# A change to a kernel

A Trainium2 kernel in raw Bass. Each change is traced through the code before it is run; then its result is given, and at the end why.

## The inputs

From the reference program:

~~~python
D_MODEL = 1024
BATCH = 1
SEQ = 128
DEPTH = 2
DEC_BATCH = 1
DEC_SEQ = 256
PAST_LEN = 128
GRID_W = 64
N_MIXERS = 2
N_SSD_LAYERS = (DEPTH + 1) // 2
N_GDN_LAYERS = DEPTH // 2
SSD_D_INNER = 2 * D_MODEL
SSD_HEADDIM = 64
SSD_HEADS = SSD_D_INNER // SSD_HEADDIM
SSD_GROUPS = 8
SSD_STATE = 128
SSD_CONV = 3
SSD_CHUNK = 128
SSD_XBC = SSD_D_INNER + 2 * SSD_GROUPS * SSD_STATE
SSD_IN = SSD_D_INNER + SSD_XBC + 2 * SSD_HEADS
GDN_K_HEADS = 8
GDN_V_HEADS = 16
GDN_HEAD_K = 128
GDN_HEAD_V = 128
GDN_QK = GDN_K_HEADS * GDN_HEAD_K
GDN_V = GDN_V_HEADS * GDN_HEAD_V
GDN_QKV = 2 * GDN_QK + GDN_V
GDN_CONV = 3
GDN_CHUNK = 64
GDN_IN = GDN_QKV + GDN_V + 4 * GDN_V_HEADS
D_FF = 2816
FFN_CONV = 3
DEEPNORM_ALPHA = (2.0 * DEPTH) ** 0.25
DEEPNORM_BETA = (8.0 * DEPTH) ** -0.25
LN_EPS = 1e-5
RMS_EPS = 1e-6
kernel_name = 'bidir_ssd_gdn_prefix_dit_step'
~~~

The reference program's inputs, by name, type and shape:

~~~text
x_prompt: float32 [1, 128, 1024]
x_sample: float32 [1, 256, 1024]
state_ssd_fwd: float32 [1, 1, 32, 64, 128]
state_ssd_bwd: float32 [1, 1, 32, 64, 128]
state_gdn_fwd: float32 [1, 1, 16, 128, 128]
state_gdn_bwd: float32 [1, 1, 16, 128, 128]
c: float32 [1, 1024]
c_ctx: float32 [1024]
w_ada: float32 [2, 1024, 6144]
b_ada: float32 [2, 6144]
ln_g: float32 [2, 2, 1024]
ln_b: float32 [2, 2, 1024]
ssd_w_in: float32 [1, 1024, 6208]
ssd_conv_w: float32 [1, 3, 4096]
ssd_conv_b: float32 [1, 4096]
ssd_dt_bias: float32 [1, 2, 32]
ssd_a_log: float32 [1, 2, 32]
ssd_d: float32 [1, 32]
ssd_norm_w: float32 [1, 2048]
ssd_w_out: float32 [1, 2048, 1024]
gdn_w_in: float32 [1, 1024, 6208]
gdn_conv_w: float32 [1, 3, 4096]
gdn_dt_bias: float32 [1, 2, 16]
gdn_a_log: float32 [1, 2, 16]
gdn_norm_w: float32 [1, 128]
gdn_w_out: float32 [1, 2048, 1024]
ffn_w_up: float32 [2, 1024, 5632]
ffn_conv_w: float32 [2, 3, 3, 2816]
ffn_conv_b: float32 [2, 2816]
ffn_w_down: float32 [2, 2816, 1024]
~~~

## The kernel

This version passes the check below. Parts that the changes do not touch are left out, as marked.

~~~python
from contextlib import ExitStack
import concourse.bass as bass
from concourse import mybir
F32 = mybir.dt.float32
F32R = mybir.dt.float32r
BF16 = mybir.dt.bfloat16
ALU = mybir.AluOpType
ACT = mybir.ActivationFunctionType
AX_X = mybir.AxisListType.X
P = 128
DEPTH = 2
D = 1024
DT = D // P
TOK = 384
# ... lines 15 to 18 left out
N_IN = 49
CONV_T = 32
# ... lines 21 to 25 left out
KT_IN = DT
KT_DOWN = FF_T // 2
ADA_T = 6 * DT
# ... lines 29 to 31 left out
SSD_H, SSD_P, SSD_G = 32, 64, 8
GDN_H, GDN_KH = 16, 8
LEVELS = 7
RAW = 4
ADA_1 = 2 * DT
SPL = 2
VEC = {}
_at = 0
for _name, _n in (("b_ada", 2 * 48), ("ln_g", 2 * 2 * DT), ("ln_b", 2 * 2 * DT), ("conv_w", 2 * CONV_T * 3),
                  ("conv_b", 2 * CONV_T), ("dt_bias", 2), ("a_log", 2), ("d_skip", 16), ("ssd_norm", 16),
# ... lines 42 to 46 left out
class Idx:
    def __init__(self, base, i=None, step=0):
        self.base, self.i, self.step = base, i, step
    def __mul__(self, n):
        return Idx(self.base * n, self.i, self.step * n)
    def __add__(self, n):
        return Idx(self.base + n, self.i, self.step)
    @property
    def val(self):
        return self.base if self.i is None else self.i * self.step + self.base
    def mod(self, m):
        assert self.i is None or self.step % m == 0
        return self.base % m
    def div(self, m):
        assert self.i is None or self.step % m == 0
        return Idx(self.base // m, self.i, self.step // m)
def steps(eng, lo, hi, body):
    n = (hi - lo) // 4
    if n > 1:
        with eng.Fori(0, n) as i:
            for k in range(4):
                body(Idx(lo + k, i, 4))
        lo += 4 * n
    for k in range(lo, hi):
        body(Idx(k))
class Phase:
    def __init__(self, name, kind, n, kt, src, raw0, own0):
        self.name, self.kind, self.n, self.kt, self.src = name, kind, n, kt, src
        self.raw0, self.own0 = raw0, own0
def trunk(nc, io):
    ctx = ExitStack()
    with ctx:
        def sem(name):
            return ctx.enter_context(nc.semaphore(name))
# ... lines 81 to 87 left out
        def put(name, shape, dt, at=None):
            where = top[0] if at is None else at
            if at is None:
# ... lines 91 to 96 left out
        ada = put("ada", [P, 2, 48, 2], F32)
        raw = put("raw", [P, RAW, KT_DOWN * P], F32)
        xr = put("xr", [P, DT, TOK], F32)
        ZW = 2 * ADA_1 - 2
# ... lines 101 to 105 left out
        whi = put("whi", [P, SPL, KT_DOWN * P], F32R)
        wlo = put("wlo", [P, SPL, KT_DOWN * P], F32R)
# ... lines 108 to 114 left out
        proj = put("proj", [P, 48, TOK], F32, at=proj0)
        conv_out = proj[:, 0:CONV_T, :]
        gate = proj[:, CONV_T:48, :]
# ... lines 118 to 127 left out
            a, b = VEC[name]
            return vec[:, a:b]
        eps = v("eps")
        ident, ones = mask("ident"), mask("ones")
        cond = v("cond").rearrange("p (k c) -> p k c", c=2)
# ... lines 133 to 142 stand in the diff
                ("gdn_out", "split", N_OUT, KT_IN, io["w_out"][1]),
                ("up1", "split", 2 * FF_T, KT_IN, io["w_up"][1]), ("down1", "split", N_DOWN, KT_DOWN, io["w_down"][1])):
            order.append(Phase(name, kind, n, kt, src, raw_n, own_n[kind]))
            raw_n += n
            own_n[kind] += n
        phase = {p.name: p for p in order}
        consts_in, x_in = sem("consts_in"), sem("x_in")
        raw_in = [sem(f"raw_in{s}") for s in range(RAW)]
        ada_used = sem("ada_used")
        hi_ready = sem("hi_ready")
        lo_ready = sem("lo_ready")
        blk_done = sem("blk_done")
# ... lines 155 to 161 left out
        conv_silu = sem("conv_silu")
        gate_done = sem("gate_done")
# ... lines 164 to 174 left out
        dt_abs, dt_exp, dt_one, dt_ln, dt_rows, dt_tr, dt_tok, dt_cum, dt_dec, dt_last, dt_ch = (
            sem(x) for x in ("dt_abs", "dt_exp", "dt_one", "dt_ln", "dt_rows", "dt_tr", "dt_tok", "dt_cum", "dt_dec",
                             "dt_last", "dt_ch"))
        out_done = sem("out_done")
        def used(b):
# ... lines 180 to 197 stand in the diff
            act.wait_ge(blk_done, (s + 1).val)
            act.activation(whi[:, s.mod(SPL), 0:p.kt * P], raw[:, b.mod(RAW), 0:p.kt * P], ACT.Copy).then_inc(hi_ready, 1)
        def split_lo(pool, p):
            def one(j):
                b, s = j + p.raw0, j + p.own0
                pool.wait_ge(hi_ready, (s + 1).val)
                pool.tensor_tensor(wlo[:, s.mod(SPL), 0:p.kt * P], raw[:, b.mod(RAW), 0:p.kt * P],
                                   whi[:, s.mod(SPL), 0:p.kt * P].bitcast(F32), ALU.subtract).then_inc(lo_ready, 1)
            steps(pool, 0, p.n, one)
        def multiply(pe, p, lo, hi, q, rhi, rlo, free, free0, banks):
            pe.sem_inc(free, banks)
            def one(j):
                s, t, half = j + p.own0, j.div(q), j.base % q
                pe.wait_ge(lo_ready, (s + 1).val)
                if half == 0:
                    pe.wait_ge(free, (t + (free0 + 1 - lo)).val)
                out = ps[:, t.mod(banks), 0:TOK]
                for k in range(p.kt):
                    a = whi[:, s.mod(SPL), k * P:(k + 1) * P]
                    b = wlo[:, s.mod(SPL), k * P:(k + 1) * P]
                    r = half * p.kt + k
                    pe.matmul(out, a, rhi[:, r, :], start=(r == 0), stop=False)
                    pe.matmul(out, a, rlo[:, r, :], start=False, stop=False)
                    mm = pe.matmul(out, b, rhi[:, r, :], start=False, stop=(r == q * p.kt - 1))
                mm.then_inc(blk_done, 1)
            steps(pe, lo, hi, one)
        def tile_done(eng, p, t, q=1):
            eng.wait_ge(blk_done, ((t + 1) * q + (p.own0 + SPL)).val)
        def staggered(eng, p, split, runs):
            for k in range(2):
                split(Idx(k))
            for lo, hi, evacuate in runs:
# ... lines 230 to 233 left out
                if ahead > lo:
                    steps(eng, lo, ahead, both)
                for k in range(max(lo, ahead), hi):
                    evacuate(Idx(k))
# ... lines 238 to 240 left out
        ada_flat = ada[:, :, :, :].rearrange("p l n c -> p (l n) c")
        arow = put("arow", [P, P], F32)
        def ada_block(pe, b, bank, k, n):
            pe.wait_ge(raw_in[b.mod(RAW)], ((b.div(RAW) + 1) * 16).val)
            for t in range(DT):
                mm = pe.matmul(ps[0:2 * n, bank, 0:P], scond[:, t, ZW - 2 * k:ZW - 2 * k + 2 * n],
                               raw[:, b.mod(RAW), t * P:(t + 1) * P],
                               start=(k == 0 and t == 0), stop=(k == n - 1 and t == DT - 1))
            mm.then_inc(ada_used, 1)
        def ada_columns(pe, n, bank):
            pe.matmul(ps[:, bank, 0:2 * n], arow[0:2 * n, :], ident[0:2 * n, 0:2 * n], start=True, stop=True).then_inc(ada_tr, 1)
        def ada_bias(dve, bank, first, n):
            return dve.tensor_tensor(ada_flat[:, bass.ds(first, n), :],
                                     ps[:, bank, 0:2 * n].rearrange("p (n c) -> p n c", c=2),
                                     v("b_ada")[:, bass.ds(first, n)].unsqueeze(2).to_broadcast([P, n, 2]), ALU.add)
        def ada_scale(dve, lay, part):
            w = ada[:, lay, part * DT:(part + 1) * DT, :]
            return dve.tensor_scalar(w, w, 1.0, None, ALU.add)
        def ada_first_pe(pe):
            pe.wait_ge(cond_silu, 1)
            for j in range(ADA_1):
                ada_block(pe, Idx(j), 5, j, ADA_1)
            pe.wait_ge(ada_row, 1)
            ada_columns(pe, ADA_1, 5)
        def ada_rows(act, bank, n):
            act.activation(arow[0:2 * n, :], ps[0:2 * n, bank, 0:P], ACT.Copy).then_inc(ada_row, 1)
        def ada_first_act(act):
            act.wait_ge(ada_used, ADA_1)
            ada_rows(act, 5, ADA_1)
        def ada_first_dve(dve):
            dve.wait_ge(ada_tr, 1)
            ada_bias(dve, 5, 0, ADA_1).then_inc(ada_ready, 1)
            dve.wait_ge(ada_ready, 1)
            ada_scale(dve, 0, 1).then_inc(ada_ready, 1)
        ADA_STEPS = 2 + SSD_G + 3
        SEQS = ((0, P, 0), (P, TOK, 1))
        def modulate_hi(act, m):
            lay, part = m // 2, 3 * (m % 2)
            act.wait_ge(ada_ready, ADA_STEPS if m else 2)
            for t in range(DT):
                act.wait_ge(ln_x, DT * (m - 1) + t + 1) if m else (act.wait_ge(x_in, 16) if t == 0 else None)
                for a, b, c in SEQS:
                    i = act.activation(hhi[:, t, a:b], xr[:, t, a:b], ACT.Identity,
                                       bias=ada[:, lay, part * DT + t, c:c + 1],
                                       scale=ada[:, lay, (part + 1) * DT + t, c:c + 1])
                i.then_inc(h_hi, 1)
        def modulate_lo(dve, m):
            lay, part = m // 2, 3 * (m % 2)
            dve.wait_ge(ada_ready, ADA_STEPS if m else 2)
            for t in range(DT):
                dve.wait_ge(ln_x, DT * (m - 1) + t + 1) if m else (dve.wait_ge(x_in, 16) if t == 0 else None)
                for a, b, c in SEQS:
                    i = dve.tensor_scalar(hmod[:, t, a:b], xr[:, t, a:b], ada[:, lay, (part + 1) * DT + t, c:c + 1],
# ... lines 294 to 336 left out
        def in_act(act, lay):
# ... lines 338 to 340 left out
            def conv_centre(t):
                tile_done(act, p, t)
                act.wait_ge(conv_silu, (t + (32 * lay + 1)).val)
                act.activation(evac[:, t.mod(2), :], ps[:, t.mod(4), 0:TOK], ACT.Identity,
                               bias=cb[:, bass.ds(t.val, 1)], scale=cw[:, t.val, 1:2]).then_inc(centre, 1)
            def silu(t):
                act.wait_ge(conv_done, (t + (36 * lay + 4 + 1)).val)
                act.activation(proj[:, t.val, :], evac[:, t.mod(2), :], ACT.Silu).then_inc(conv_silu, 1)
# ... lines 349 to 351 left out
            def gate_tile(t):
                tile_done(act, p, t)
                act.activation(proj[:, t.val, :], ps[:, t.mod(4), 0:TOK], ACT.Silu).then_inc(gate_done, 1)
# ... lines 355 to 406 left out
        def up_act(act, lay):
# ... lines 408 to 410 left out
            def tile_centre(j):
# ... lines 412 to 414 left out
                act.activation(evac[:, t.mod(2), :], ps[:, j.mod(4), 0:TOK], ACT.Identity,
                               bias=fb[:, bass.ds(t.val, 1)], scale=fw[:, t.val, 4:5]).then_inc(f_centre, 1)
# ... lines 417 to 498 left out
        def decay_dve(dve, lay):
# ... lines 500 to 505 left out
            tile_done(dve, phase[("ssd_in", "gdn_in")[lay]], Idx(48))
# ... lines 507 to 531 left out
            if lay == 0:
                dve.tensor_tensor(wdt, dec_s[:, :, 64:128], tok_s[:, 0], ALU.mult).then_inc(dt_last, 1)
            else:
                dve.tensor_tensor(bec, dec_g[:, :, 0:32], tok_g[:, :, 32:64], ALU.mult).then_inc(dt_last, 1)
# ... lines 536 to 557 left out
        stg = tmp("stg", [P, 2, 4, TOK])
        s0 = tmp("s0", [P, 2, 2, 256])
# ... lines 560 to 571 left out
        st_sb = tmp("st_sb", [P, 2, 512])
        ADA_G = (2 * ADA_T - ADA_1) // SSD_G
        s_stg = [sem(f"s_stg{k}") for k in range(2)]
        s_out = [sem(f"s_out{k}") for k in range(2)]
        (s_a, s_xtok, s_gm, s_r, s_seg, s_exp, s_ge, s_xw, s_st, s_dec, s_new, s_stout, s_xdt, s_mm, s_yc, s_y,
         s_yt, s_vt, s_v) = (sem(x) for x in (
             "s_a", "s_xtok", "s_gm", "s_r", "s_seg", "s_exp", "s_ge", "s_xw", "s_st", "s_dec", "s_new", "s_stout",
             "s_xdt", "s_mm", "s_yc", "s_y", "s_yt", "s_vt", "s_v"))
        s_it = sem("s_it")
        def groups(eng, body):
            with eng.Fori(0, SSD_G // 2) as i:
                for b in range(2):
                    body(Idx(b, i, 2), lambda c, b=b, i=i: Idx(3 * b + c, i, 6), b)
        def tokens(c):
            return slice(c * P, (c + 1) * P)
        def heads(ap, n):
# ... lines 588 to 607 stand in the diff
                    act.wait_ge(s_a, (u(c) + 1).val)
                    act.wait_ge(s_xdt, (u(c) + 1).val)
                    act.wait_ge(s_st, (u(c) + 1).val)
                    act.activation(xtok[:, b, c, :], ps[:, c, 0:TOK], ACT.Copy).then_inc(s_xtok, 1)
                act.wait_ge(s_st, (u(0) + 7).val)
                act.wait_ge(s_out[b], (g.div(2) * 16 + 16).val)
                act.activation(st_sb[:, b, :], ps[:, 7, :], ACT.Copy).then_inc(s_stout, 1)
                for c in range(NCH):
# ... lines 616 to 633 stand in the diff
            pool.wait_ge(blk_done, phase["ssd_in"].own0 + N_IN + SPL)
            def group(g, u, b):
                def dt_a(c, d):
                    return tok_s[:, 1, c, bass.ds((g * 4 + 32 * d).val, 4)]
                def segments(c):
                    pool.wait_ge(s_seg, (u(c) + 1).val)
                    m = ("le", "ge")
                    for d in range(2):
                        i = pool.tensor_tensor(h4(seg_r[:, u(c).mod(2), d, :]),
                                               mask(m[d]).unsqueeze(1).to_broadcast([P, 4, P]), heads(dt_a(c, d), P), ALU.mult)
                    i.then_inc(s_r, 1)
                def x_dt(c):
                    pool.wait_ge(s_xtok, (u(c) + 4).val)
                    pool.wait_ge(s_mm, (u(c) + 1).val)
                    for d in range(2):
                        i = pool.tensor_tensor(h4(xdt[:, u(c).mod(2), d, :]), h4(xtok[:, b, c, 0:256]),
                                               heads(tok_s[:, 0, c, bass.ds((g * 4 + 32 * d).val, 4)], SSD_P), ALU.mult)
                    i.then_inc(s_xdt, 1)
                def weighted(c, d, k):
                    return pool.tensor_tensor(h4(xw[:, b, k, :]), h4(xtok[:, b, c, 0:256]),
                                              heads(wdt[:, c, bass.ds((g * 4 + 32 * d).val, 4)], SSD_P), ALU.mult)
                segments(0)
                for c in range(NCH):
                    pool.wait_ge(s_xtok, (u(c) + 4).val)
                    pool.wait_ge(s_st, (u(c) + 1).val)
                    if c == CTX:
                        weighted(c, 0, 0)
                    i = weighted(c, (1, 0, 1)[c], c + 1)
                    i.then_inc(s_xw, 1)
                pool.wait_ge(s_stg[b], (g.div(2) * 64 + 64).val)
                for d in range(2):
                    pool.wait_ge(s_new, (g * 2 + (d + 1)).val)
                    pool.tensor_tensor(h4(sdec[:, b, d, :]), h4(s0[:, b, d, :]),
                                       heads(dec_s[:, 1 + d, bass.ds((g * 4 + (128 + 32 * d)).val, 4)], SSD_P),
                                       ALU.mult).then_inc(s_dec, 1)
                x_dt(0)
                segments(1)
                x_dt(1)
                segments(2)
                x_dt(2)
            groups(pool, group)
        def ssd_pe(pe):
            for s, n in ((s_seg, 2), (s_mm, 2), (s_st, 6), (s_yt, 2)):
                pe.sem_inc(s, n)
            def group(g, u, b):
                pe.wait_ge(s_stg[b], (g.div(2) * 64 + 64).val)
                for c in range(NCH):
                    pe.wait_ge(s_xtok, (u(c) + 1).val)
                    pe.wait_ge(s_gm, (u(c) + 1).val)
                    for k in range(3):
                        pe.transpose(ps[:, c, k * P:(k + 1) * P], stg[:, b, k, tokens(c)], ident)
                    pe.matmul(ps[:, c, 3 * P:4 * P], stg[:, b, 2, tokens(c)], stg[:, b, 3, tokens(c)],
# ... lines 686 to 692 left out
                def outputs(c):
                    y = 5 + u(c).mod(2)
                    pe.wait_ge(s_v, (u(c) + 1).val)
# ... lines 696 to 698 left out
                    if c != CTX:
                        pe.wait_ge(s_new, (g * 2 + 6).val)
                        f, w = (s0[:, b, 0, :], s1[:, b, 1, :]) if c == LAT1 else (s1[:, b, 0, :], s0[:, b, 1, :])
                        pe.matmul(ps[:, 4, 0:256], stg[:, b, 3, tokens(c)], f, start=True, stop=True)
                        pe.matmul(ps[:, 4, 256:512], stg[:, b, 3, tokens(c)], w, start=True, stop=True)
# ... lines 704 to 711 left out
                        i = pe.transpose(ps[:, 5 + u(c).mod(2), 256 + k * P:256 + (k + 1) * P],
                                         ytok[:, u(c).mod(2), k * P:(k + 1) * P], ident)
                    i.then_inc(s_yt, 1)
                def ada_blocks(lo, hi):
                    if lo == 0:
# ... lines 717 to 723 stand in the diff
                for c in range(NCH):
                    pe.wait_ge(s_xw, (u(c) + 1).val)
                    if c == CTX:
                        pe.wait_ge(s_new, (g * 2 + 4).val)
                    if c == LAT1:
                        pe.wait_ge(s_stout, (g + 1).val)
# ... lines 730 to 747 left out
                ada_columns(pe, ADA_G, 3)
            groups(pe, group)
        def ssd_dve(dve):
            zg, dskip = gate, v("d_skip")
            def group(g, u, b):
# ... lines 753 to 765 left out
                def combine(c):
# ... lines 767 to 775 left out
                    for d in range(2):
                        i = dve.tensor_tensor(h4(inter[:, d * 256:(d + 1) * 256]), h4(ps[:, 4, d * 256:(d + 1) * 256]),
                                              heads(dec_s[:, c, bass.ds((g * 4 + 32 * d).val, 4)], SSD_P), ALU.mult)
# ... lines 779 to 783 left out
                def gated_out(c):
                    dve.wait_ge(s_yt, (u(c) + 3).val)
                    dve.wait_ge(s_v, (u(c) + 1).val)
                    for k in range(2):
                        i = dve.scalar_tensor_tensor(vtmp[:, u(c).mod(2), k, :], stg[:, b, k, tokens(c)], dskip[:, bass.ds((g * 2 + k).val, 1)],
# ... lines 789 to 791 left out
                    z = zg[:, bass.ds((g * 2).val, 2), tokens(c)]
                    dve.tensor_tensor(z, z, vtmp[:, u(c).mod(2)], ALU.mult).then_inc(s_v, 1)
# ... lines 794 to 808 left out
                ada_bias(dve, 3, (g * ADA_G + ADA_1).val, ADA_G).then_inc(ada_ready, 1)
            dve.wait_ge(gate_done, 20)
            groups(dve, group)
            dve.wait_ge(ada_ready, 2 + SSD_G)
            for lay, part in ((0, 4), (1, 1), (1, 4)):
                ada_scale(dve, lay, part).then_inc(ada_ready, 1)
        def rms_act(act):
# ... lines 816 to 819 left out
            act.wait_ge(s_v, 2 + 3 * SSD_G)
# ... lines 821 to 828 left out
        def mixer_hi(act, lay):
            def one(t):
                if lay == 0:
                    act.wait_ge(y_scaled, (t + 1).val)
                act.activation(yhi[:, t.val, :], gate[:, t.val, :], ACT.Copy).then_inc(y_hi, 1)
            steps(act, 0, 16, one)
        def mixer_lo(dve, lay):
# ... lines 836 to 841 left out
            def one(t):
                if lay == 0:
                    dve.scalar_tensor_tensor(gate[:, t.val, :], gate[:, t.val, :], nw[:, bass.ds(t.val, 1)], rstd,
                                             ALU.mult, ALU.mult).then_inc(y_scaled, 1)
# ... lines 846 to 855 left out
        l_sq, l_mm, l_std, l_inv, l_done = (sem(x) for x in ("l_sq", "l_mm", "l_std", "l_inv", "l_done"))
        def l2_act(act):
            def square(t):
                act.wait_ge(l_mm, (t + 1).val)
                act.activation(evac[:, t.mod(2) + 6, :], proj[:, t.val, :], ACT.Square).then_inc(l_sq, 1)
# ... lines 861 to 868 left out
            act.wait_ge(conv_silu, 2 + 2 * CONV_T)
            square(Idx(0))
            for lo, hi, f in ((0, 8, q_root), (8, 15, k_root)):
# ... lines 872 to 874 left out
                steps(act, lo, hi, both)
            k_root(Idx(15))
        def l2_pe(pe):
            pe.sem_inc(l_mm, 2)
            def one(t):
                pe.wait_ge(l_sq, (t + 1).val)
                pe.wait_ge(l_std, (t + 1).val)
                pe.matmul(ps[:, 4 + t.mod(2), 0:TOK], ones, evac[:, t.mod(2) + 6, :], start=True, stop=True).then_inc(l_mm, 1)
            steps(pe, 0, 16, one)
        def l2_dve(dve):
            def one(t):
                dve.wait_ge(l_std, (t + 3).val)
                dve.wait_ge(l_done, (t + 1).val)
                dve.reciprocal(evac[:, t.mod(2) + 2, :], evac[:, t.mod(2) + 4, :]).then_inc(l_inv, 1)
                dve.wait_ge(l_inv, (t + 3).val)
                dve.tensor_tensor(proj[:, t.val, :], proj[:, t.val, :], evac[:, t.mod(2) + 2, :], ALU.mult).then_inc(l_done, 1)
            steps(dve, 0, 16, one)
        st[0] = scratch0
        stq = tmp("stq", [P, 4, TOK])
# ... lines 894 to 905 left out
        stv = put("stv", [P, 4, TOK], F32, at=O_at)
# ... lines 907 to 914 left out
        S0 = put("S0", [P, 2, 512], F32, at=V_at)
# ... lines 916 to 918 left out
        (g_r, g_kkq, g_kk, g_seg, g_e, g_et, g_vt, g_vtok, g_ke, g_n, g_qk, g_off, g_w1, g_u0, g_t0, g_rst, g_v1, g_ut,
         g_u, g_t, g_bv, g_kt, g_ktok, g_tr, g_ks, g_rr, g_vn, g_vd, g_st, g_sd, g_s1, g_so, g_om, g_ss, g_rs, g_on,
         g_yt, g_v, g_c, g_sum, g_sq, g_stg, g_s0, g_sout, lev_in, lev_ready) = (sem(x) for x in (
             "g_r g_kkq g_kk g_seg g_e g_et g_vt g_vtok g_ke g_n g_qk g_off g_w1 g_u0 g_t0 g_rst g_v1 g_ut g_u g_t g_bv "
             "g_kt g_ktok g_tr g_ks g_rr g_vn g_vd g_st g_sd g_s1 g_so g_om g_ss g_rs g_on g_yt g_v g_c g_sum g_sq g_stg g_s0 "
             "g_sout lev_in lev_ready").split())
# ... lines 925 to 927 left out
        SLOT = (2, 3, 0, 1, 0, 1)
        def turns(eng, body):
            with eng.Fori(0, HG) as i:
                body(i, lambda k, n: Idx(k, i, n))
        class Chain:
            def __init__(self, eng, s, i, per_turn):
                self.eng, self.s, self.i, self.per, self.n = eng, s, i, per_turn, 0
            def __call__(self, ins):
                self.n += 1
                ins.then_inc(self.s, 1)
                self.eng.wait_ge(self.s, self.i * self.per + self.n)
# ... lines 939 to 942 left out
        def col(t, c, first, d, i):
            return t[:, c, bass.ds(i * 4 + (first + GDN_H * d), 4)]
        def half(ap, l, odd):
            return ap.rearrange("p n (b t s) -> p n b t s", t=2, s=1 << l)[:, :, :, odd, :]
        def half1(ap, l, odd):
# ... lines 948 to 963 stand in the diff
                    act.wait_ge(g_n, (u + 1).val)
                    act.wait_ge(g_et, (u + 1).val)
                    act.activation(ge[:, :], ps[:, 7, :], ACT.Exp).then_inc(g_e, 1)
                    act.wait_ge(g_vt, (u + 1).val)
                    act.activation(vtok[:, c, :], ps[:, 2 * c + 1, :], ACT.Copy).then_inc(g_vtok, 1)
                for l in range(1, LEVELS):
                    for c in range(NCH):
                        act.wait_ge(g_ut, at(3 * (l - 1) + c + 1, 18).val)
                        for d in range(2):
                            a = act.activation(half(U[:, c, 4 * d:4 * d + 4, :], l, 1 - d),
                                               packed(ps[:, 2 * c + 1, 256 * d:256 * d + 256], l), ACT.Copy)
                        a.then_inc(g_u, 1)
                        if l < LEVELS - 1:
                            for d in range(2):
# ... lines 978 to 984 stand in the diff
                act.activation(ktok[:, 2, :], ps[:, 7, 0:256], ACT.Copy).then_inc(g_ktok, 1)
                def solved(q):
                    act.wait_ge(g_tr, at(q + 1, 6).val)
                    act.activation(vn[:, q, :], ps[:, (0, 1, 4, 5, 4, 5)[q], :], ACT.Copy).then_inc(g_vn, 1)
                def state_out(q):
                    act.wait_ge(g_st, at(q + 1, 4).val)
                    act.activation(rhs[:, SLOT[q], :], ps[:, 6 + q, :], ACT.Copy).then_inc(g_so, 1)
                for q in range(4):
# ... lines 993 to 1001 stand in the diff
            act.wait_ge(g_v, 1 + 3 * HG)
            act.wait_ge(g_sout, 16 + 32 * HG)
        def gdn_pool(pool):
            pool.wait_ge(lev_ready, 1)
            def turn(i, at):
                pool.wait_ge(g_stg, at(48, 48).val)
                pool.wait_ge(g_vn, at(1, 6).val)
                for c in range(NCH):
                    pool.wait_ge(g_seg, at(c + 1, 3).val)
                    for d, m in enumerate(("gt", "lt")):
                        a = pool.tensor_tensor(h4(gr[:, d, :]), mask(m).unsqueeze(1).to_broadcast([P, 4, P]),
                                               heads4(col(tok_g, c, 0, d, i)), ALU.mult)
                    a.then_inc(g_r, 1)
                def off(l, c):
                    for d in range(2):
                        a = pool.tensor_tensor(Noff[:, c, 4 * d:4 * d + 4, :], N[:, c, 4 * d:4 * d + 4, :],
                                               level[:, d, l, :].unsqueeze(1).to_broadcast([P, 4, P]), ALU.mult)
                    a.then_inc(g_off, 1)
                for c in range(NCH):
                    pool.wait_ge(g_vt, at(3, 3).val)
                    pool.wait_ge(g_n, at(c + 2, 3).val)
                    off(0, c)
                for c in range(NCH):
                    pool.wait_ge(g_off, at(c + 1, 21).val)
                    for d in range(2):
                        a = pool.tensor_tensor(T[:, c, 4 * d:4 * d + 4, :], Noff[:, c, 4 * d:4 * d + 4, :],
                                               ident.unsqueeze(1).to_broadcast([P, 4, P]), ALU.add)
                    a.then_inc(g_t0, 1)
                for l in range(1, LEVELS):
                    for c in range(NCH):
                        pool.wait_ge(g_w1, at(3 * (l - 1) + c + 1, 21).val)
                        if l == 1:
                            pool.wait_ge(g_t0, at(c + 1, 3).val)
                        off(l, c)
                pool.wait_ge(g_off, at(21, 21).val)
                for q, (c, d) in enumerate(TASKS):
                    pool.wait_ge(g_vtok, at(c + 1, 3).val)
                    pool.tensor_tensor(h4(bv[:, q, :]), h4(vtok[:, c, :]), heads4(col(tok_g, c, 32, d, i)),
                                       ALU.mult).then_inc(g_bv, 1)
                pool.wait_ge(g_s0, at(16, 16).val)
                for d in range(2):
                    pool.tensor_tensor(h4(S1[:, d, :]), h4(S0[:, d, :]), heads4(col(dec_g, 1 + d, 64, d, i)),
                                       ALU.mult).then_inc(g_sd, 1)
                for c in range(NCH):
                    pool.wait_ge(g_ss, at(c + 1, 3).val)
                    pool.tensor_tensor(ss[:, c, 2, :], ss[:, c, 1, :], eps[:, 3:4].to_broadcast([P, 4]), ALU.pow).then_inc(g_rs, 1)
            turns(pool, turn)
        def gdn_pe(pe):
            for s, n in ((g_seg, 1), (g_et, 1)):
                pe.sem_inc(s, n)
            def turn(i, at):
                pe.wait_ge(g_stg, at(48, 48).val)
                pe.wait_ge(g_v, at(1, 3).val)
                for c in range(NCH):
                    tk = tokens(c)
                    pe.wait_ge(g_kk, at(c + 1, 3).val)
                    for k in range(2):
                        mm = pe.matmul(ps[:, 6, k * 256:(k + 1) * 256].rearrange("p (t n) -> p t n", t=2),
                                       stq[:, k, tk], stq[:, k:k + 3:2, tk], start=True, stop=True)
# ... lines 1061 to 1065 left out
                    for h in range(4):
                        mm = pe.transpose(ps[:, 2 * c + 1, h * P:(h + 1) * P], stv[:, h, tk], ident)
# ... lines 1068 to 1079 left out
                for l in range(1, LEVELS):
# ... lines 1081 to 1094 left out
                    for c in range(NCH):
# ... lines 1096 to 1107 left out
                        mm.then_inc(g_ut, 1)
# ... lines 1109 to 1148 left out
                def back(c):
                    pe.wait_ge(g_on, at(c + 1, 3).val)
                    pe.wait_ge(g_v, at(c + 1, 3).val)
# ... lines 1152 to 1158 left out
                pe.wait_ge(g_s0, at(16, 16).val)
# ... lines 1160 to 1167 left out
                for q in (2, 3):
                    pe.wait_ge(g_so, at(q - 1, 2).val)
# ... lines 1170 to 1185 left out
        def gdn_dve(dve):
            nw = v("gdn_norm")
            def turn(i, at):
# ... lines 1189 to 1223 left out
                for l in range(1, LEVELS):
                    for c in range(NCH):
# ... lines 1226 to 1228 left out
                        else:
                            dve.wait_ge(g_ut, at(3 * (l - 2) + c + 1, 18).val)
# ... lines 1231 to 1241 left out
                def right_side(q):
# ... lines 1243 to 1245 left out
                    r = rhs[:, SLOT[q], :]
# ... lines 1247 to 1280 left out
                def gated_out(c):
                    dve.wait_ge(g_yt, at(c + 1, 3).val)
                    z = gate[:, bass.ds(i * 4, 4), tokens(c)]
                    dve.scalar_tensor_tensor(z, h4(ps[:, 7, :]), nw[:, 0:1], z, ALU.mult, ALU.mult).then_inc(g_v, 1)
# ... lines 1285 to 1304 left out
            turns(dve, turn)
        block = ctx.enter_context(nc.Block())
        @block.sync
        def _(sp):
            sp.dma_start(vec[:], io["vec"]).then_inc(consts_in, 16)
# ... lines 1310 to 1317 stand in the diff
            for b in range(2):
                sp.wait_ge(s_out[b], 16 * (SSD_G // 2 + 1))
        @block.gpsimd
        def _(pool):
            for lay in range(DEPTH):
                split_lo(pool, phase[("ssd_in", "gdn_in")[lay]])
                (ssd_pool, gdn_pool)[lay](pool)
                for name in (("ssd_out", "gdn_out")[lay], f"up{lay}", f"down{lay}"):
                    split_lo(pool, phase[name])
        @block.scalar
        def _(act):
            act.sem_inc(g_hi, 2)
            for s, n in ((s_xtok, 3), (s_exp, 1), (conv_silu, 2), (f_silu, 2), (l_std, 2), (g_e, 1), (g_vn, 1),
                         (g_sout, 16)):
# ... lines 1332 to 1338 left out
            for lay in range(DEPTH):
# ... lines 1340 to 1349 left out
                back_act(act, ("ssd_out", "gdn_out")[lay], 2 * lay)
# ... lines 1351 to 1355 left out
        @block.tensor
        def _(pe):
            pe.sem_inc(blk_done, SPL)
            pe.wait_ge(consts_in, 32)
            for lay in range(DEPTH):
# ... lines 1361 to 1371 left out
                back_pe(pe, ("ssd_out", "gdn_out")[lay], 2 * lay, yhi, ylo)
# ... lines 1373 to 1378 left out
        @block.vector
        def _(dve):
            dve.memset(scond[:, :, :], 0.0).then_inc(cond_zero, 1)
            for s, n in ((resid, 2), (s_gm, 3), (s_ge, 2), (s_xdt, 6), (s_new, 4), (s_yc, 1), (s_v, 2),
                         (s_out[0], 16), (s_out[1], 16),
                         (l_inv, 2), (l_done, 2), (g_kk, 1), (g_n, 1), (g_v, 1)):
# ... lines 1385 to 1404 left out
def layouts(q):
    import numpy as np
    f = {k: np.asarray(a) for k, a in q.items()}
    def cols(a):
        a = a.reshape(a.shape[:-1] + (-1, P))
        return np.moveaxis(a, -1, 0)
    def blocks(w, kt, q):
        w = np.pad(w, ((0, 0), (0, -w.shape[1] % P)))
        m = w.shape[1] // P
        w = w.reshape(q, kt, P, m, P)
        return np.ascontiguousarray(w.transpose(3, 0, 2, 1, 4)).reshape(m * q, P, kt * P)
    vec = np.zeros((P, NVEC), np.float32)
# ... lines 1417 to 1423 left out
    cw = np.stack([f["ssd_conv_w"][0], f["gdn_conv_w"][0]])
    fill("conv_w", cols(cw).transpose(0, 1, 3, 2))
    cb = np.zeros((2, CONV_T * P), np.float32)
    cb[0] = f["ssd_conv_b"][0]
    fill("conv_b", cols(cb))
    for name, s, g in (("dt_bias", "ssd_dt_bias", "gdn_dt_bias"), ("a_log", "ssd_a_log", "gdn_a_log")):
        a = np.zeros((P, 2), np.float32)
# ... lines 1431 to 1433 left out
    fill("d_skip", cols(np.repeat(f["ssd_d"][0], SSD_P)))
# ... lines 1435 to 1438 left out
    fill("cond", cols(np.stack([f["c_ctx"], f["c"][0]])).transpose(0, 2, 1))
    vec[:, VEC["eps"][0]:VEC["eps"][1]] = np.array([LN_EPS, RMS_EPS, P * RMS_EPS, -0.5], np.float32)
    p, n = np.arange(P)[:, None], np.arange(P)[None, :]
    masks = np.stack([p == n, p <= n, p >= n, p > n, p < n, p >= 0 * n], 1).astype(np.float32)
    lev = np.zeros((P, 2, LEVELS, P), np.float32)
# ... lines 1444 to 1448 left out
    x = np.concatenate([f["x_prompt"][0], f["x_sample"][0]], 0)
    sin, gin = f["ssd_w_in"][0], f["gdn_w_in"][0]
    sin = np.concatenate([sin[:, 2048:6144], sin[:, :2048], sin[:, 6144:]], 1)
    up = []
    for w in f["ffn_w_up"]:
        a = blocks(w, KT_IN, 1)
        up.append(np.stack([a[:FF_T], a[FF_T:]], 1).reshape(2 * FF_T, P, KT_IN * P))
    s_ssd = np.stack([f["state_ssd_fwd"][0, 0], f["state_ssd_bwd"][0, 0]])
    s_ssd = s_ssd.reshape(2, SSD_G, 256, P).transpose(1, 3, 0, 2)
    s_gdn = np.stack([f["state_gdn_fwd"][0, 0], f["state_gdn_bwd"][0, 0]])
    s_gdn = s_gdn.reshape(2, 4, 4, P, P).transpose(1, 3, 0, 2, 4)
# ... lines 1460 to 1466 stand in the diff
        "w_down0": blocks(f["ffn_w_down"][0], KT_DOWN, 2), "w_down1": blocks(f["ffn_w_down"][1], KT_DOWN, 2),
    }
    return {k: np.ascontiguousarray(a) for k, a in out.items()}
def kernel(**inputs):
    import numpy as np
    import concourse.bacc as bacc
    from concourse.bass_utils import run_bass_kernel_spmd as run
    nc = bacc.Bacc("TRN2", target_bir_lowering=False, num_devices=1)
    arrays, dram = {}, {}
# ... lines 1476 to 1482 stand in the diff
    trunk(nc, dram)
    r = run(nc, [arrays], core_ids=[0]).results[0]
    y = r["y_out"].transpose(2, 1, 0).reshape(TOK, D)
    s = r["o_ssd_out"].transpose(2, 0, 3, 1).reshape(2, 1, 1, SSD_H, SSD_P, P)
    g = r["o_gdn_out"].reshape(4, P, 2, 4, P).transpose(2, 0, 3, 1, 4).reshape(2, 1, 1, GDN_H, P, P)
    got = (y[None, :P], y[None, P:], s[0], s[1], g[0], g[1])
    return tuple(np.ascontiguousarray(a) for a in got)
~~~

## The check

Each version is built for the chip and then run in the instruction-level simulator with its race detector on. The run must end, and the outputs must be finite and agree with the reference within bounds. A version can fail by a data race, a semaphore race, a deadlock, NaN or inf, wrong values, a read of memory that it has not written, or a refusal by the build. The simulator fills memory that was never written with NaN and refuses most reads of bytes that still belong to an earlier tile.

## Change 1, to the kernel above

~~~diff
--- before.py
+++ after.py
@@ -133,10 +133,9 @@
         ps = ctx.enter_context(nc.psum_tensor("ps", [P, 8, 512], F32))
         order, raw_n, own_n = [], 0, {"ada": 0, "split": 0}
         for name, kind, n, kt, src in (
-                ("ada_first", "ada", ADA_1, KT_IN, io["w_ada"][0]),
+                ("ada_first", "ada", ADA_1, KT_IN, io["w_ada"][0:ADA_1]),
                 ("ssd_in", "split", N_IN, KT_IN, io["w_in"][0]),
-                ("ada_rest0", "ada", ADA_T - ADA_1, KT_IN, io["w_ada"][0][ADA_1:ADA_T]),
-                ("ada_rest1", "ada", ADA_T, KT_IN, io["w_ada"][1]),
+                ("ada_rest", "ada", 2 * ADA_T - ADA_1, KT_IN, io["w_ada"][ADA_1:2 * ADA_T]),
                 ("ssd_out", "split", N_OUT, KT_IN, io["w_out"][0]),
                 ("up0", "split", 2 * FF_T, KT_IN, io["w_up"][0]), ("down0", "split", N_DOWN, KT_DOWN, io["w_down"][0]),
                 ("gdn_in", "split", N_IN, KT_IN, io["w_in"][1]),
@@ -180,18 +179,22 @@
             for p in order:
                 if p.raw0 <= b < p.raw0 + p.n:
                     return (ada_used if p.kind == "ada" else lo_ready), p.own0 + b - p.raw0
+        def load_block(sp, p, j):
+            b = j + p.raw0
+            if j.i is not None or j.base >= RAW:
+                sp.wait_ge(ada_used if p.kind == "ada" else lo_ready, (j + (p.own0 - RAW + 1)).val)
+            elif b.base >= RAW:
+                s, count = used(b.base - RAW)
+                sp.wait_ge(s, count + 1)
+            sp.dma_start(raw[:, b.mod(RAW), 0:p.kt * P], p.src[j.val]).then_inc(raw_in[b.mod(RAW)], 16)
         def load_weights(sp, p):
-            def one(j):
-                b = j + p.raw0
-                if j.base >= RAW:
-                    sp.wait_ge(ada_used if p.kind == "ada" else lo_ready, (j + (p.own0 - RAW + 1)).val)
-                elif b.base >= RAW:
-                    s, count = used(b.base - RAW)
-                    sp.wait_ge(s, count + 1)
-                sp.dma_start(raw[:, b.mod(RAW), 0:p.kt * P], p.src[j.val]).then_inc(raw_in[b.mod(RAW)], 16)
+            load_first(sp, p)
+            load_rest(sp, p)
+        def load_first(sp, p):
             for k in range(RAW):
-                one(Idx(k))
-            steps(sp, RAW, p.n, one)
+                load_block(sp, p, Idx(k))
+        def load_rest(sp, p):
+            steps(sp, RAW, p.n, lambda j: load_block(sp, p, j))
         def split_hi(act, p, j):
             b, s = j + p.raw0, j + p.own0
             act.wait_ge(raw_in[b.mod(RAW)], ((b.div(RAW) + 1) * 16).val)
@@ -588,20 +591,37 @@
             return ap.unsqueeze(2).to_broadcast([P, 4, n])
         def h4(ap):
             return ap.rearrange("p (h n) -> p h n", h=4)
+        def stage(eng, g, b):
+            gg = g.val % SSD_G
+            eng.dma_start(stg[:, b, 0:2, :], proj[:, bass.ds(gg * 2, 2), :]).then_inc(s_stg[b], 16)
+            eng.dma_start(stg[:, b, 2, :], proj[:, gg + 16, :]).then_inc(s_stg[b], 16)
+            eng.dma_start(stg[:, b, 3, :], proj[:, gg + 24, :]).then_inc(s_stg[b], 16)
+            eng.dma_start(s0[:, b, :, :], io["s_ssd"][gg]).then_inc(s_stg[b], 16)
+        def ssd_sp(sp):
+            p = phase["ada_rest"]
+            load_first(sp, p)
+            def group(g, u, b):
+                def block(n):
+                    load_block(sp, p, Idx(ADA_G * b + n, g.i, 2 * ADA_G))
+                for n in range(4, 8):
+                    block(n)
+                if b == 0:
+                    sp.wait_ge(conv_silu, 2 + CONV_T)
+                    sp.wait_ge(blk_done, phase["ssd_in"].own0 + N_IN + SPL)
+                    sp.wait_ge(dt_last, 1)
+                sp.wait_ge(s_v, (u(0) + 2).val)
+                stage(sp, g + 1, 1 - b)
+                sp.wait_ge(s_stout, (g + 1).val)
+                sp.dma_start(io["o_ssd"][g.val], st_sb[:, b, :].rearrange("p (d n) -> p d n", d=2)).then_inc(s_out[b], 16)
+                for n in (8, 9) if b else (8, 9, 10, 11, 12, 13):
+                    block(n)
+            groups(sp, group)
         def ssd_act(act):
-            s0_in = io["s_ssd"]
-            def stage(g, b):
-                gg = (g if isinstance(g, int) else g.val) % SSD_G
-                act.dma_start(stg[:, b, 0:2, :], proj[:, bass.ds(gg * 2, 2), :]).then_inc(s_stg[b], 16)
-                act.dma_start(stg[:, b, 2, :], proj[:, gg + 16, :]).then_inc(s_stg[b], 16)
-                act.dma_start(stg[:, b, 3, :], proj[:, gg + 24, :]).then_inc(s_stg[b], 16)
-                act.dma_start(s0[:, b, :, :], s0_in[gg]).then_inc(s_stg[b], 16)
             act.wait_ge(conv_silu, 2 + CONV_T)
             act.wait_ge(blk_done, phase["ssd_in"].own0 + N_IN + SPL)
             act.wait_ge(dt_dec, 1)
             act.wait_ge(dt_last, 1)
-            stage(0, 0)
-            stage(1, 1)
+            stage(act, Idx(0), 0)
             def group(g, u, b):
                 act.wait_ge(s_stg[b], (g.div(2) * 64 + 64).val)
                 for c in range(NCH):
@@ -616,18 +636,12 @@
                     act.wait_ge(s_seg, (u(c) + 3).val)
                     act.wait_ge(s_ge, (u(c) + 1).val)
                     act.activation(e_s[:, u(c).mod(2), :], ps[:, 3, :], ACT.Exp).then_inc(s_exp, 1)
-                    if c == 0:
-                        act.wait_ge(s_stout, (g + 1).val)
-                        act.dma_start(io["o_ssd"][g.val], st_sb[:, b, :].rearrange("p (d n) -> p d n", d=2))\
-                           .then_inc(s_out[b], 16)
                 act.wait_ge(ada_used, (g * ADA_G + (ADA_1 + ADA_G)).val)
                 act.wait_ge(ada_tr, (g + 1).val)
                 ada_rows(act, 0, ADA_G)
-                act.wait_ge(s_v, (u(2) + 3).val)
-                stage(g + 2, b)
             groups(act, group)
             for b in range(2):
-                act.wait_ge(s_stg[b], 64 * (SSD_G // 2 + 1))
+                act.wait_ge(s_stg[b], 64 * (SSD_G // 2 + 1 - b))
                 act.wait_ge(s_out[b], 16 * (SSD_G // 2 + 1))
         def ssd_pool(pool):
             pool.wait_ge(dt_last, 1)
@@ -717,7 +731,7 @@
                         pe.wait_ge(s_gm, (u(0) + 4).val)
                     for n in range(lo, hi):
                         ada_block(pe, Idx(ada0 + ADA_G * b + n, g.i, 2 * ADA_G), 0, n, ADA_G)
-                ada0 = phase["ada_rest0"].raw0
+                ada0 = phase["ada_rest"].raw0
                 pe.wait_ge(ada_ready, (g + 2).val)
                 segment(0)
                 ada_blocks(0, 3)
@@ -948,16 +962,28 @@
             return ap.rearrange("p (b t s) -> p b t s", t=2, s=1 << l)[:, :, odd, :]
         def packed(ap, l):
             return ap.rearrange("p (n b s) -> p n b s", n=4, s=1 << l)
+        def gdn_sp(sp):
+            sp.wait_ge(dt_last, 2)
+            sp.wait_ge(l_done, 2 + 16)
+            sp.wait_ge(gate_done, 40)
+            def turn(i, at):
+                sp.wait_ge(g_v, at(1, 3).val)
+                sp.wait_ge(g_sout, at(16, 32).val)
+                sp.dma_start(stq[:, 0:2, :], proj[:, bass.ds(i * 2 + 8, 2), :]).then_inc(g_stg, 16)
+                sp.dma_start(stq[:, 2:4, :], proj[:, bass.ds(i * 2, 2), :]).then_inc(g_stg, 16)
+                sp.dma_start(stv[:, :, :], proj[:, bass.ds(i * 4 + 16, 4), :]).then_inc(g_stg, 16)
+                sp.wait_ge(g_ut, at(18, 18).val)
+                sp.dma_start(S0[:, :, :], io["s_gdn"][i]).then_inc(g_s0, 16)
+                for q in range(2):
+                    sp.wait_ge(g_so, at(q + 1, 2).val)
+                    sp.dma_start(io["o_gdn"][i][:, q, :], rhs[:, SLOT[q], :]).then_inc(g_sout, 16)
+            turns(sp, turn)
         def gdn_act(act):
             act.wait_ge(dt_last, 2)
             act.wait_ge(l_done, 2 + 16)
             act.wait_ge(gate_done, 40)
             def turn(i, at):
                 act.wait_ge(g_v, at(1, 3).val)
-                act.wait_ge(g_sout, at(16, 32).val)
-                act.dma_start(stq[:, 0:2, :], proj[:, bass.ds(i * 2 + 8, 2), :]).then_inc(g_stg, 16)
-                act.dma_start(stq[:, 2:4, :], proj[:, bass.ds(i * 2, 2), :]).then_inc(g_stg, 16)
-                act.dma_start(stv[:, :, :], proj[:, bass.ds(i * 4 + 16, 4), :]).then_inc(g_stg, 16)
                 for c in range(NCH):
                     u = at(c, 3)
                     act.wait_ge(g_seg, (u + 2).val)
@@ -978,7 +1004,6 @@
                                 a = act.activation(half(T[:, c, 4 * d:4 * d + 4, :], l, d),
                                                    packed(ps[:, 2 * c, 256 * d:256 * d + 256], l), ACT.Copy)
                             a.then_inc(g_t, 1)
-                act.dma_start(S0[:, :, :], io["s_gdn"][i]).then_inc(g_s0, 16)
                 act.wait_ge(g_kt, at(1, 2).val)
                 act.activation(ktok[:, 0:2, :], ps[:, 6, :].rearrange("p (c n) -> p c n", c=2), ACT.Copy)
                 act.wait_ge(g_kt, at(2, 2).val)
@@ -993,9 +1018,6 @@
                     solved(q)
                 for q in range(2):
                     state_out(q)
-                for q in range(2):
-                    act.wait_ge(g_so, at(q + 1, 2).val)
-                    act.dma_start(io["o_gdn"][i][:, q, :], rhs[:, SLOT[q], :]).then_inc(g_sout, 16)
                 solved(4)
                 solved(5)
             turns(act, turn)
@@ -1310,8 +1332,16 @@
             sp.dma_start(masks[:], io["masks"]).then_inc(consts_in, 16)
             sp.dma_start(lev32[:], io["level"]).then_inc(lev_in, 16)
             sp.dma_start(xr[:], io["x"]).then_inc(x_in, 16)
-            for p in order:
-                load_weights(sp, p)
+            for name in ("ada_first", "ssd_in"):
+                load_weights(sp, phase[name])
+            ssd_sp(sp)
+            for name in ("ssd_out", "up0", "down0", "gdn_in"):
+                load_weights(sp, phase[name])
+            load_first(sp, phase["gdn_out"])
+            gdn_sp(sp)
+            load_rest(sp, phase["gdn_out"])
+            for name in ("up1", "down1"):
+                load_weights(sp, phase[name])
             sp.wait_ge(ln_x, 2 * DEPTH * DT)
             sp.dma_start(io["y"], xr[:]).then_inc(out_done, 16)
             sp.wait_ge(out_done, 16)
@@ -1460,7 +1490,7 @@
     out = {
         "vec": vec, "masks": masks, "level": lev, "x": cols(x).transpose(0, 2, 1),
         "s_ssd": s_ssd, "s_gdn": s_gdn.reshape(4, P, 2, 512),
-        "w_ada0": blocks(f["w_ada"][0], KT_IN, 1), "w_ada1": blocks(f["w_ada"][1], KT_IN, 1),
+        "w_ada": np.concatenate([blocks(w, KT_IN, 1) for w in f["w_ada"]]),
         "w_in0": blocks(sin, KT_IN, 1), "w_in1": blocks(gin, KT_IN, 1),
         "w_out0": blocks(f["ssd_w_out"][0], KT_IN, 2), "w_out1": blocks(f["gdn_w_out"][0], KT_IN, 2),
         "w_up0": up[0], "w_up1": up[1],
@@ -1476,7 +1506,7 @@
     for name, a in layouts(inputs).items():
         arrays[name + "_in"] = a
         dram[name] = nc.dram_tensor(name + "_in", a.shape, F32, kind="ExternalInput").ap()
-    for k in ("w_ada", "w_in", "w_out", "w_up", "w_down"):
+    for k in ("w_in", "w_out", "w_up", "w_down"):
         dram[k] = [dram.pop(k + "0"), dram.pop(k + "1")]
     for name, shape in (("y", (P, DT, TOK)), ("o_ssd", (SSD_G, P, 2, 256)), ("o_gdn", (4, P, 2, 512))):
         dram[name] = nc.dram_tensor(name + "_out", shape, F32, kind="ExternalOutput").ap()
~~~

### Trace

1. The diff in order.
- Phase table: `ada_rest0` and `ada_rest1` merge into `ada_rest`, n = 2·48 − 16 = 80, source `io["w_ada"][16:96]`.
- `load_weights` splits into `load_block`, `load_first`, `load_rest`; it touches `raw`, `raw_in`, `ada_used` and `lo_ready`.
- New `stage` and `ssd_sp` put the loads of `stg` and `s0`, the `o_ssd` store and the `ada_rest` loads on the SP queue. `ssd_act` keeps only `stage(act, Idx(0), 0)`; its final `s_stg` wait becomes 64·(5 − b).
- `ssd_pe`: `ada0` is taken from `ada_rest`.
- `gdn_sp` takes the loads of `stq`, `stv` and `S0` and the `o_gdn` stores from `gdn_act`.
- The SP block calls phases explicitly, with `gdn_out` split around `gdn_sp`.
- Host side: one `w_ada` array of 96 blocks, no longer popped as a pair.

2. Phase numbering. `ada_first` has 16 blocks at raw 0, `ssd_in` 49 at raw 16, and `ada_rest` starts at raw 65 with `own0` 16. The old pair had 32 + 48 = 80 blocks at the same places, so later phases keep their numbers. The host concatenation gives 48 + 48 blocks, and [16:96] is the old order. Shapes agree.

3. `load_block` condition. The old test was `j.base >= RAW`; the new one is `j.i is not None or j.base >= RAW`. With a loop index the wait is `ada_used >= j + 13` for `ada_rest`. For j = 4 that is 17: the 16 first blocks plus rest block 0, whose slot (69 mod 4 = 1, same as 65) is being reused. Correct. For Idx(0..3), `used(b − 4)` names raw 61..64, the last `ssd_in` blocks, through `lo_ready`. Correct.

4. Does `stage(sp, g + 1, 1 - b)` overwrite a buffer in use? It waits `s_v >= (u(0) + 2)` = 3g + 2. `s_v` starts at 2 from the DVE block and takes three `gated_out` increments per group, the total being confirmed by `act.wait_ge(s_v, 2 + 3 * SSD_G)`. Thus at g = 0 the count 2 is enough for unused buffer 1. At g = 1 the count 5 means that group 0 is finished, and buffer 0 is rewritten for group 2. At g = 7 the count 23 means group 6 is finished. The old wait, `u(2) + 3` = 3g + 5 before staging g + 2, asks the same of the buffer's previous user. The overwrite is ordered.

5. Can increments of `s_stg[0]` from two queues satisfy the wrong wait? ACT posts 64 for group 0. SP's next increments to it come in group 1, after `s_v` reaches 5, and that count needs group 0, whose consumers waited for 64. Buffer 0 receives groups 0, 2, 4, 6, 8, making 320; buffer 1 receives 1, 3, 5, 7, making 256. The final waits of 64·5 and 64·4 match. The rule in the Trainium skill's page "DMA: Bandwidth & Descriptors", that only the full increment shows landed data, is kept since each wait needs the whole of the posted total.

6. Does the store of `st_sb` read finished data? SP waits `s_stout >= g + 1`, which ACT's copy posts. ACT's overwrite waits `s_out[b] >= g.div(2) * 16 + 16`: 16 at g = 0 from the initial increment, 32 at g = 2 after the store. This closes.

7. Are all 80 `ada_rest` blocks loaded? `block(n)` builds `Idx(ADA_G * b + n, g.i, 2 * ADA_G)`, so j = 10b + n + 20i. `load_first` gives j = 0..3.
- i = 0, b = 0: n = 4..7, then 8..13, giving j = 4..13.
- i = 0, b = 1: n = 4..7, then `(8, 9)`, giving j = 14..19.
- i = 1, b = 0: n = 4..7 first, giving j = 24..27, then 28..33.
- i = 1, b = 1: j = 34..39.
The precedence of `for n in (8, 9) if b else (8, 9, 10, 11, 12, 13)` selects (8, 9) for b = 1. Nothing issues j = 20, 21, 22, 23. The same gap is at 40..43 and 60..63. The total is 4 + 4·16 = 68, twelve short of 80.

8. Might the PE skip those blocks? Its call is `ada_block(pe, Idx(ada0 + ADA_G * b + n, g.i, 2 * ADA_G), 0, n, ADA_G)`. With i = 1, b = 0, n = 0 that is raw 65 + 20 = 85, and `ada_blocks(0, 3)` is printed, so n = 0 is taken in every group. ACT also waits `ada_used >= g * ADA_G + (ADA_1 + ADA_G)`, ten uses per group. All blocks are needed.

9. Counts at raw 85. The slot is 85 mod 4 = 1, and the PE waits `raw_in[1] >= (21 + 1) * 16` = 352. Loads issued into slot 1 are raw 1, 5, ..., 81, which is 21 loads and 336. Raw 81 is j = 16. The next load into slot 1 would be j = 24, raw 89.

10. Could j = 24 supply the missing 16, turning the fault into wrong values instead? Before that DMA, SP waits `ada_used >= 24 + 13` = 37. The count after rest blocks 0..19 is 16 + 20 = 36. The 37th increment is the matmul of rest block 20, the one the PE holds at 352. SP issues in program order and later loads stand behind this wait, so no other load comes. PE and SP wait on each other: 336 against 352, and 36 against 37.

11. Is some earlier failure possible in groups 0 and 1? SP's j = 4..7 wait for uses of blocks 0..3, and 8 onward follow the `s_stout` wait. The exact PE positions of the later `ada_blocks` calls are left out, so the interleaving there cannot be fully walked; a misfit would also be a hang. The printed accesses up to this point are ordered by steps 3 to 6.

12. GDN part. `load_first` for `gdn_out` uses the last `gdn_in` slots through `lo_ready`, and `load_rest` follows `gdn_sp`. In `gdn_sp` the stores wait on `g_so` and the stages on `g_v` and `g_sout`, with counts 3i + 1 and 32i + 16 as before. The `S0` load waits `g_ut` at 18 per turn, a wait ACT also met before its load. The overlay declarations under `S0` are partly left out. This phase comes after the stall in any case.

13. Operands: the staged DMAs go SBUF to SBUF or DRAM to SBUF and touch no PSUM. `gg` is an int for `Idx(0)` and a register expression with the same modulus form otherwise. No build obstacle is visible.

14. Weighing. The missing loads are fixed by the loop bounds and do not depend on timing. The forecast is a hang at the start of the second trip of the SSD loop at the latest, when the PE wants rest block 20 and SP waits for its use before loading block 24.

Verdict before the run: it deadlocks (chance of passing: 2 in 100).

### Result

The version deadlocked.

~~~text
DeadlockException: Deadlock detected!
simulate(): machine quiescent with 40 timeline(s) still parked — deadlock:
  Core 0: PE waits for SP, SP waits for PE.
  The program has branches, so an instruction said to be still to come may never run.
  Core 0: PE is stuck at I-4357 (Matmult, kernel.py:249): raw_in1 (Sem103) is 336 and must be >= 352. SP I-251 (DMACopy, kernel.py:189) a
~~~

## Trying a fix

Step 7 found it: no call loads blocks 20 to 23. The PE's 336 against 352 on raw_in1 is step 9's count for block 20. The cut message names SP I-251, likely step 10's wait. A repair must load n = 0..3 every trip, never block 80.

~~~diff
--- before.py
+++ after.py
@@ -600,9 +600,9 @@
         def ssd_sp(sp):
             p = phase["ada_rest"]
-            load_first(sp, p)
+            sp.wait_ge(lo_ready, phase["ssd_in"].own0 + N_IN)
             def group(g, u, b):
                 def block(n):
                     load_block(sp, p, Idx(ADA_G * b + n, g.i, 2 * ADA_G))
-                for n in range(4, 8):
+                for n in range(4 if b else 0, 8):
                     block(n)
                 if b == 0:
~~~

Each trip now loads 0 to 13 and 14 to 19 plus 20i, so 80 blocks, none past the phase. On the first trip the indexed waits for 13 to 16 uses do not guard the ssd_in slots; the new lo_ready wait for 49 does. Blocks 20 to 23 wait only for uses of 16 to 19. The remaining risk is the moved staging and the GDN phase, which the stall hid. Chance of passing: 82 in 100.

The patched version passed the check.

The patched version passed, so all 80 `ada_rest` blocks arrive and the GDN phase that the stall hid runs to the end; it was not run on a chip. The patch cures the fault. It orders a little more than it must: the first prefetches now wait for `lo_ready` at 49, where blocks 0 to 2 needed 46 to 48. Most `ada_blocks` calls of the PE are on left-out lines, so that these loads come early enough for each of them rests on the run. "A repair must load n = 0..3 every trip" is too strong: `load_first` already covered trip 0.

## Why change 1 failed

The deciding rule is the code's own semaphore arithmetic: a counted wait that no instruction can still satisfy never ends. A loop that refills the ring of `raw` slots has to issue each block of the phase once, and the blocks of one slot in the order in which the PE uses them.

Before the change `load_weights` ran `steps(sp, RAW, p.n, one)` after its first four blocks, so its bounds came from the phase's own count.

A chip would hang as well: the Trainium skill's page "Debugging Trainium Hangs" lists unsatisfiable semaphore waits as a cause. Not run on a chip.

The trace in hindsight. The forecast of the trace was right, and for the real cause. Step 7 decided it by unrolling the block indices across trips, and steps 8 to 10 hold with it.

The result settles the doubt of step 11, which rested on left-out `ada_blocks` calls: the PE reached rest block 20, so the first two groups did not stall. Step 12 rested partly on left-out overlay lines, and its phase was not reached in the failing run; the patched version ran through it and passed. No second fault showed.

To carry over. When a prefetch stream is moved into a rolled loop with a prologue and uneven inner ranges, list the block indices across the boundary between two trips and compare their total with the phase's block count.
